# A change to a kernel

A Trainium2 kernel in Tile. Each change is traced through the code before it is run; then its result is given, and at the end why.

## The inputs

From the reference program:

~~~python
D_MODEL = 1024
BATCH = 1
SEQ = 512
DEPTH = 2
MLA_HEADS = 8
QK_NOPE_DIM = 64
QK_ROPE_DIM = 32
V_HEAD_DIM = 64
Q_LORA_RANK = 384
KV_LORA_RANK = 256
ROPE_THETA = 10000.0
Q_BLOCK = 128
MLA_WIDTH = MLA_HEADS * V_HEAD_DIM
POOL_WINDOWS = (2, 4, 8, 16)
POOL_GROUP_DIM = 64
POOL_WIDTH = len(POOL_WINDOWS) * POOL_GROUP_DIM
SG_HEADS = 4
SG_HEAD_DIM = 64
SG_WIDTH = SG_HEADS * SG_HEAD_DIM
SG_CHUNK = 128
D_MIX = MLA_WIDTH + POOL_WIDTH + SG_WIDTH
IN_COLS = Q_LORA_RANK + KV_LORA_RANK + QK_ROPE_DIM + POOL_WIDTH + 2 * SG_WIDTH
D_FF = -(-(8 * D_MODEL) // (3 * 256)) * 256
EPS = 1e-6
GRID_W = 64
CTX_LEN = 256
N_EVEN = (DEPTH + 1) // 2
N_ODD = DEPTH // 2
H_A = 4
DK_A = 128
DV_A = 128
H_B = 4
DK_B = 64
DV_B = 128
CONV_W = 3
CHUNK = 32
MIX_W = H_A * DV_A + H_B * DV_B
N_HEADS_C = 8
N_KV_C = 2
GROUP_C = N_HEADS_C // N_KV_C
HEAD_DIM = 128
AXIS_DIM = HEAD_DIM // 2
D_QKV_C = (N_HEADS_C + 2 * N_KV_C) * HEAD_DIM
D_FF_2 = ((8 * D_MODEL // 3 + 255) // 256) * 256
def setup_inputs(seed=0):
    out = dict(first_inputs(seed))
    for name, value in second_inputs(seed + 1).items():
        if name != "x":
            out[name + "_2"] = value
    return out
def setup_inputs(seed=0):
    import zlib
    import numpy as np
    out = dict(_drawn_inputs(seed))
    spreads = {}
    factors = {'q_norm': 8.0,
     'kv_norm': 6.834,
     'norm_g_2': 2.742,
     'hgrn_lb_2': 4.798,
     'ab_out_g_2': 8.0,
     'attn_qk_g_2': 8.0}
    for name, (base, spread) in spreads.items():
        noise = np.random.default_rng([zlib.crc32(name.encode()), seed]).standard_normal(out[name].shape)
        drawn = base * np.exp(spread * noise) if base else spread * noise
        out[name] = __import__('jax').numpy.asarray(drawn.astype(out[name].dtype))
    for name, factor in factors.items():
        out[name] = (out[name] * factor).astype(out[name].dtype)
    return out
~~~

## The kernel

This version passes the check below. Parts that the changes do not touch are left out, as marked.

~~~python
from contextlib import ExitStack
import numpy as np
import concourse.bass as bass
import concourse.tile as tile
from concourse import mybir
F32 = mybir.dt.float32
F32R = mybir.dt.float32r
I32 = mybir.dt.int32
AF = mybir.ActivationFunctionType
ALU = mybir.AluOpType
AX = mybir.AxisListType
PSUM = bass.MemoryType.PSUM
P = 128
S = 512
SC = 256
T2 = S + SC
KD = 8
NF = 22
EPS = 1e-6
WU = 1024
GROUPS = [2, 4, 4, 4, 4, 4]
XS = 14
RAW = 3
AHEAD = 300
def _cols(v):
    return np.ascontiguousarray(v.reshape(-1, P).T)
def _units(w, cols):
    kt = w.shape[0] // P
    wz = np.concatenate([w, np.zeros((w.shape[0], 1), w.dtype)], axis=1)
    out = []
    for c in cols:
        b = wz[:, np.asarray(c)].reshape(kt, P, -1).transpose(1, 0, 2)
        out.append(b.reshape(-1))
    return out
def _rng(a, n=P):
    return list(range(a, a + n))
def _down(w):
    out, f = [], 0
    for g in GROUPS:
        b = w[f * P:(f + g) * P].reshape(g, P, KD, P)
        for d in range(0, KD, 2):
            out.append(b[:, :, d:d + 2].transpose(1, 2, 0, 3).reshape(-1))
        f += g
    return out
OFF = {}
class _Units:
    def __init__(self, src):
        self.src, self.at, self.parts = src, 0, []
    def add(self, key, arrs):
        for n, b in enumerate(arrs):
            OFF[(self.src, key, n)] = self.at
            self.at += b.size
            self.parts.append(b.reshape(-1))
    def array(self):
        return np.concatenate(self.parts)
def _ffn(w, l, wg, wu, wd):
    g = _units(wg, [_rng(f * P) for f in range(NF)])
    u = _units(wu, [_rng(f * P) for f in range(NF)])
    d = _down(wd)
    f = 0
    for n, grp in enumerate(GROUPS):
        for _ in range(grp):
            w.add(("f", l, f), [g[f], u[f]])
            f += 1
        w.add(("d", l, n), d[4 * n:4 * n + 4])
# ... lines 66 to 113 left out
def _pack_second(i):
# ... lines 115 to 126 left out
    w.add("bv", _units(wi, [_rng(3072 + h * P) for h in range(4)]))
    w.add("gate", _units(wi, [_rng(1024 + h * P) for h in range(4)] + [_rng(3584 + h * P) for h in range(4)]))
    w.add("abo", _units(i["ab_w_out_2"][0], [_rng(d * P) for d in range(KD)]))
    def ffn(l):
        wf = i["ffn_w_in_2"][l]
        _ffn(w, l, wf[:, :NF * P], wf[:, NF * P:], i["ffn_w_out_2"][l])
# ... lines 133 to 176 left out
    same = (m[:, None] // 32) == (m[None, :] // 32)
# ... lines 178 to 182 left out
    tt = np.arange(S)
    ang = np.concatenate([(tt // 64).astype(np.float32)[None, :] * inv2[:, None],
                          (tt % 64).astype(np.float32)[None, :] * inv2[:, None]], axis=0).astype(np.float32)
    cs, sn = np.cos(ang).astype(np.float32), np.sin(ang).astype(np.float32)
    c["axl"] = np.concatenate([np.concatenate([cs, cs], 0), np.concatenate([sn, -sn], 0)], axis=1)
    c["cst"] = np.concatenate([np.eye(P, dtype=np.float32), col], axis=1)
    c["cnt"] = np.concatenate(cnt, axis=1)
    return c
def pack(i):
    i = {k: np.asarray(v) for k, v in i.items()}
    a = _pack_first(i)
    a.update(_pack_second(i))
    a.update(_constants())
    return a
class Banks:
    def __init__(self, *t):
        self.t = t
    def __getitem__(self, i):
        return self.t[i[1]][i[0], i[2]]
class Body:
    def __init__(self, tc, ctx, ap):
        self.tc, self.nc, self.ap = tc, tc.nc, ap
        nc = self.nc
        self.n = 0
        self.other = []
        self.side = []
        self.pre = []
        self.lo_eng = nc.vector
        pool = lambda name, bufs=1, **k: ctx.enter_context(tc.tile_pool(name=name, bufs=bufs, **k))
        self.pc = pool("const")
        self.pw = pool("weights", reuse_waits="tile")
        self.ps = pool("psum", space=PSUM, reuse_waits="tile")
        self.cst = self.pc.tile([P, 132], F32, tag="cst", name="cst")
        nc.sync.dma_start(self.cst, ap["cst"])
        self.ident = self.cst[:, 0:P]
        self.vec1 = self.pc.tile([P, 2 * NV1 + 8], F32, tag="vec1", name="vec1")
        nc.sync.dma_start(self.vec1, ap["vec1"])
        self.ones = self.pc.tile([P, P], F32, tag="ones", name="ones")
        nc.vector.memset(self.ones, 1.0)
        self.vec2 = self.pc.tile([P, NV2], F32, tag="vec2", name="vec2")
        nc.sync.dma_start(self.vec2, ap["vec2"])
        self.epsc = self.pc.tile([P, 1], F32, tag="epsc", name="epsc")
        nc.vector.memset(self.epsc, EPS)
        self.ada = [self.pc.tile([P, 48, 2], F32, tag=f"ada{l}", name=f"ada{l}") for l in range(2)]
        self.mod = [[self.pc.tile([P, 8, 2], F32, tag=f"mod{l}{j}", name=f"mod{l}{j}") for j in range(4)] for l in range(2)]
    def nm(self, s):
        self.n += 1
        return f"{s}_{self.n}"
    def wload(self, src, key, u=0, n=WU):
        nc = self.nc
        off = OFF[(src, key, u)]
        raw = self.pw.tile([P, WU], F32, tag="raw", bufs=RAW, name=self.nm("raw"))
        hi = self.pw.tile([P, WU], F32R, tag="whi", bufs=2, name=self.nm("whi"))
        lo = self.pw.tile([P, WU], F32R, tag="wlo", bufs=2, name=self.nm("wlo"))
        with self.tc.high_priority(offset=AHEAD):
            nc.sync.dma_start(raw[:, :n], self.ap[src][off:off + P * n].rearrange("(p n) -> p n", p=P))
            nc.scalar.activation(hi[:, :n], raw[:, :n], AF.Copy)
            self.lo_eng.tensor_tensor(lo[:, :n], raw[:, :n], hi[:, :n].bitcast(F32), ALU.subtract)
        return hi, lo
    def mm(self, out, ah, al, bh, bl, start, stop):
        t = self.nc.tensor
        t.matmul(out, ah, bh, start=start, stop=False, skip_group_check=True)
        t.matmul(out, ah, bl, start=False, stop=False, skip_group_check=True)
        t.matmul(out, al, bh, start=False, stop=stop, skip_group_check=True)
    def split(self, hi, lo, src):
        nc = self.nc
        nc.scalar.activation(hi, src, AF.Copy)
        nc.vector.tensor_tensor(lo, src, hi.bitcast(F32), ALU.subtract)
    def split_scaled(self, hi, lo, src, col):
        nc = self.nc
        nc.scalar.activation(hi, src, AF.Copy, scale=col)
        nc.vector.scalar_tensor_tensor(lo, src, col, hi.bitcast(F32), ALU.mult, ALU.subtract)
    def aux(self):
        return self.ps.tile([P, 512], F32, tag="b", bufs=8, name=self.nm("b"))
    def mmtile(self):
        return Banks(self.aux(), self.aux())
    def act(self, *a, **k):
        self.other.append(self.nc.scalar.activation(*a, **k).ins)
    def log_exp(self):
        if self.other:
            with ExitStack() as es:
                for ins in self.other[-16:]:
                    es.enter_context(self.tc.issue_after(ins))
                self.nc.scalar.preload_act_table_set("natural_log_exp_and_others")
            self.other = []
    def rstd(self, out, v, y, t):
        nc = self.nc
        self.log_exp()
        nc.scalar.activation(y, v, AF.Ln)
        nc.scalar.activation(y, y, AF.Exp, scale=-0.5)
        nc.vector.scalar_tensor_tensor(t, y, -0.5, y, ALU.mult, ALU.mult)
        nc.vector.tensor_tensor(t, t, v, ALU.mult)
        nc.vector.scalar_tensor_tensor(out, t, 1.5, y, ALU.add, ALU.mult)
    def load_x(self):
        for k in range(KD):
            self.nc.sync.dma_start(self.x[k], self.ap["xT"][k * P:(k + 1) * P, :])
    def feed1(self, k, gcol, h, sq, acc, c=slice(0, S)):
        nc = self.nc
        xs = self.x[k][:, c]
        if k == 0:
            nc.scalar.activation(acc[:, c], xs, AF.Square)
        else:
            t = sq.tile([P, S], F32, tag="sq", bufs=2, name=self.nm("sq"))
            nc.scalar.activation(t[:, c], xs, AF.Square)
            nc.gpsimd.tensor_tensor(acc[:, c], acc[:, c], t[:, c], ALU.add)
        if h is not None:
            self.split_scaled(h[k][0], h[k][1], xs, self.vec1[:, gcol + k:gcol + k + 1])
    def stats1(self, pool, acc, c=slice(0, S)):
        nc = self.nc
        ps = self.aux()
        nc.tensor.matmul(ps[:, c], self.ones, acc[:, c], start=True, stop=True)
        v = pool.tile([P, S], F32, tag="v1", bufs=1, name=self.nm("v1"))
        r = pool.tile([P, S], F32, tag="r1", bufs=1, name=self.nm("r1"))
        nc.vector.tensor_scalar(v[:, c], ps[:, c], 1.0 / 1024, EPS, ALU.mult, ALU.add)
        self.rstd(r[:, c], v[:, c], acc[:, c], r[:, c])
        return v, r
    def rope_table(self, pool):
# ... lines 300 to 303 left out
        pi = pt.tile([P, S], I32, tag="pi", name="pi")
        a = pt.tile([P, S], F32, tag="pa", name="pa")
        k = pt.tile([P, S], F32, tag="pk", name="pk")
        u = pt.tile([P, S], F32, tag="pu", name="pu")
# ... lines 308 to 324 left out
    def mixer1(self, l, h, acc):
# ... lines 326 to 328 left out
        p = es.enter_context(tc.tile_pool(name=f"mix{l}", bufs=1, reuse_waits="tile"))
        T = lambda tag, bufs=1, shape=(P, S), dt=F32: p.tile(list(shape), dt, tag=tag, bufs=bufs, name=self.nm(tag))
        R = lambda tag, bufs=1, shape=(P, S): T(tag, bufs, shape, F32R)
        W = S + 16
        X = lambda n=S, dt=F32: p.tile([P, W], dt, tag="t", bufs=XS, name=self.nm("t"))[:, :n]
        vcol = lambda n, j: self.vec1[:, vb + V1[n] + j:vb + V1[n] + j + 1]
        rc = T("rc", 1, (P, 8))
        def column(dst, src):
            ps = self.aux()
            for t in range(4):
                nc.tensor.matmul(ps[:, 2 * t:2 * t + 2], src[0:1, t * P:(t + 1) * P], self.ones[0:1, 0:2],
                                 start=(t == 0), stop=(t == 3), skip_group_check=True)
            nc.vector.tensor_copy(dst, ps[:, 0:8:2])
        def project(key, u):
            ps = self.aux()
            wh, wl = self.first or self.wload("w1", (key, l), u)
            self.first = None
            for k in range(KD):
                s = slice(k * P, (k + 1) * P)
                self.mm(ps, wh[:, s], wl[:, s], h[k][0], h[k][1], k == 0, k == KD - 1)
            return ps
        def lora(name, n, upto=None, hl=(), a=None):
            hl = list(hl)
            for j in range(len(hl), upto or n // P):
                ps = project(name, j)
                hi, lo = R(f"{name}h{j}"), R(f"{name}l{j}")
# ... lines 355 to 357 left out
                hl.append((hi, lo))
                if a is not None:
                    nc.gpsimd.tensor_tensor(q, q, a, ALU.add)
                a = q
            return hl, a
        def lora_norm(name, a, n):
            pst = self.aux()
            nc.tensor.matmul(pst, self.ones, a, start=True, stop=True)
            rr = T(f"{name}r")
            nc.vector.scalar_tensor_tensor(rr, pst, 1.0 / n, v1, ALU.mult, ALU.add)
            self.rstd(rr, rr, X(), X())
            return rr
# ... lines 370 to 413 left out
        def qprep(h_):
            wq = self.wkq
            ps = self.aux()
            for k in range(3):
                o = 256 + (h_ % 2) * 384 + k * P
                c = slice(o, o + P)
                self.mm(ps, wq[0][:, c], wq[1][:, c], cq[k][0], cq[k][1], k == 0, k == 2)
            qt = X()
            nc.vector.tensor_tensor(qt, ps, tq, ALU.mult)
            qh, ql = R("qh", 2), R("ql", 2)
            self.split(qh, ql, qt)
            qT[h_] = (qh, ql)
        def attend(h_, qp, po):
# ... lines 427 to 434 left out
            for q in range(2):
# ... lines 436 to 444 left out
                prs.append(pr)
            yield
            pth, ptl = R("pth", 2, (P, 4, 256)), R("ptl", 2, (P, 4, 256))
            for q, pr in enumerate(prs):
# ... lines 449 to 452 left out
                self.split(pth[:, :, s], ptl[:, :, s], pt.rearrange("p (k q) -> p k q", k=4))
            yield
            if qp == 0:
                po[h_] = self.aux()
            s = slice(qp * 256, qp * 256 + 256)
            c = slice(j * P, (j + 1) * P)
            for k in range(4):
                self.mm(po[h_][:, s], vh[:, k, c], vl[:, k, c], pth[:, k, :], ptl[:, k, :], k == 0 and qp == 0, k == 3)
            if qp == 1:
                o = slice(64 * hh, 64 * hh + 64)
                self.split(h[j][0][o], h[j][1][o], po.pop(h_)[o])
        def pooling():
            sm = T("wp", 1, (P, 2 * P))
# ... lines 466 to 485 left out
        def pooling_out(sm, dps):
            for j in range(2):
                ps = self.aux()
                nc.tensor.matmul(ps, sm[:, j * P:(j + 1) * P], dps[j], start=True, stop=True)
                self.split_scaled(h[4 + j][0], h[4 + j][1], ps, vcol("pool", j))
# ... lines 491 to 551 left out
        live = []
        for n in range(16 + 2):
            if n < 16:
                live.append(attend(n // 2, n % 2, po))
            for g in reversed(live[-3:]):
                next(g, None)
            if n > 1:
                next(fill, int)()
            if l == 1:
                self.ada_step(0)
# ... lines 562 to 578 left out
    def ffn1(self, p, h, acc, feed, l, half=None):
        nc = self.nc
        T = lambda tag, bufs: p.tile([P, S], F32, tag=tag, bufs=bufs, name=self.nm(tag))
        R = lambda tag: p.tile([P, S], F32R, tag=tag, bufs=8, name=self.nm(tag))
# ... lines 583 to 604 left out
        for gi, g in enumerate(GROUPS):
            last = gi == len(GROUPS) - 1
            while len(hid) < g + (not last):
                unit(f)
                f += 1
            if last and half:
                break
            for d in range(KD):
# ... lines 613 to 636 left out
    def run(self):
        nc, tc = self.nc, self.tc
        eb = ExitStack()
        pb = eb.enter_context(tc.tile_pool(name="blk1", bufs=1, side="right"))
        xall = pb.tile([P, KD, S], F32, tag="x", name="x")
        self.x = [xall[:, k, :] for k in range(KD)]
        self.bt = pb.tile([P, S], F32, tag="bt", name="bt")
        acc = pb.tile([P, S], F32, tag="acc", name="acc")
        ea = ExitStack()
        pa = ea.enter_context(tc.tile_pool(name="ha", bufs=1))
        ha = [(pa.tile([P, S], F32R, tag=f"hah{k}", name=f"hah{k}"), pa.tile([P, S], F32R, tag=f"hal{k}", name=f"hal{k}"))
              for k in range(KD)]
        es = ExitStack()
        p0 = es.enter_context(tc.tile_pool(name="start", bufs=1))
# ... lines 651 to 660 left out
        for l in range(2):
# ... lines 662 to 664 left out
            pf = ef.enter_context(tc.tile_pool(name=f"ffn{l}", bufs=1, reuse_waits="tile", side="right"))
            hb = [(pf.tile([P, S], F32R, tag=f"hbh{k}", name=f"hbh{k}"), pf.tile([P, S], F32R, tag=f"hbl{k}", name=f"hbl{k}"))
# ... lines 667 to 674 left out
    def ada_setup(self, p):
        nc = self.nc
        self.sc = self.pc.tile([P, 8, 32], F32, tag="adasc", name="adasc")
        nc.vector.memset(self.sc, 0.0)
        self.adag = [self.ada_steps(l) for l in range(2)]
        self.act(self.sc[:, :, 0:2], self.vec2[:, 0:16].rearrange("p (k s) -> p k s", s=2), AF.Silu)
    def ada_steps(self, l):
        nc = self.nc
        for q in range(6):
            ps = self.aux()
            for k in range(KD):
                raw = self.pw.tile([P, WU], F32, tag="raw", bufs=RAW, name=self.nm("raw"))
# ... lines 687 to 690 left out
                if k < KD - 1:
                    yield
            row = self.pc.tile([P, 256], F32, tag="adar", bufs=1, name=self.nm("adar"))
            nc.vector.tensor_copy(row, ps[:, 0:256])
            yield
            pt = self.aux()
            for i in range(2):
# ... lines 698 to 702 left out
            for s in range(2):
                nc.vector.tensor_tensor(dst[:, :, :, s], ptv[:, :, :, s], bias, ALU.add)
            yield
    def ada_step(self, l, n=1):
        for _ in range(n):
            next(self.adag[l], None)
    def ada_fold(self, l):
        nc = self.nc
        a = self.ada[l]
        for n, m in ((0, 1), (1, 2), (2, 4), (3, 5)):
            o = V2["ng"] + (l * 4 + n) * 8
            g = self.vec2[:, o:o + 8].unsqueeze(2).to_broadcast([P, 8, 2])
            src = a[:, m * 8:m * 8 + 8, :]
            if n in (0, 2):
                nc.vector.scalar_tensor_tensor(self.mod[l][n], src, 1.0, g, ALU.add, ALU.mult)
            else:
                nc.vector.tensor_tensor(self.mod[l][n], src, g, ALU.mult)
    def shift2(self, l, m):
        sh = self.ada[l][:, m * 8:m * 8 + 8, :]
        self.split(self.hh[:, :, SC:SC + 2], self.hl[:, :, SC:SC + 2], sh)
    def feed2(self, k, x, o, w, l, n, acc, tmp=None):
# ... lines 724 to 726 left out
        else:
            t = (tmp or self.T)()
            nc.scalar.activation(t[:, :w], x, AF.Square)
            nc.gpsimd.tensor_tensor(acc[:, o:o + w], acc[:, o:o + w], t[:, :w], ALU.add)
# ... lines 731 to 736 left out
    def stats2(self, acc, o, w, div=1024):
        nc = self.nc
        self.log_exp()
        for a in range(o, o + w, 256):
            ps = self.aux()
            nc.tensor.matmul(ps[:, :256], self.ones, acc[:, a:a + 256], start=True, stop=True)
            nc.scalar.activation(acc[:, a:a + 256], ps[:, :256], AF.Ln, scale=1.0 / div, bias=self.epsc)
        nc.scalar.activation(acc[:, o:o + w], acc[:, o:o + w], AF.Exp, scale=-0.5)
    SEG = ((0, SC + 2), (SC + 2, S))
    SEGL = ((SC, SC + 2), (2 * SC + 2, SC))
    def proj2(self, seg, key, u=0):
        if self.pre:
            return self.pre.pop(0)
        ps = self.mmtile()
        wh, wl = self.wload("w2", key, u)
        self.mm2(ps, wh, wl, 0, [(self.hh[:, k, :], self.hl[:, k, :]) for k in range(KD)], seg)
        return ps
    PART = ((0, 0, 0, SC + 2), (1, 0, SC + 2, SC), (1, SC, 2 * SC + 2, SC))
    PARTL = ((0, 0, SC, SC + 2), (1, 0, 2 * SC + 2, SC))
    def first2(self, parts, units, pend):
        t = self.nc.tensor
        ps = [self.mmtile() for _ in units]
        ws = [self.wload("w2", *u) for u in units]
        for (b, c, o, n), f in zip(parts, pend):
            for p, w in zip(ps, ws):
                for k in range(KD):
                    s = slice(k * P, (k + 1) * P)
                    for i, (x, y) in enumerate(((w[0], self.hh), (w[0], self.hl), (w[1], self.hh))):
                        t.matmul(p[:, b, c:c + n], x[:, s], y[:, k, o:o + n], start=(k == 0 and i == 0 and c == 0),
                                 stop=(k == KD - 1 and i == 2), skip_group_check=True)
                    self.tick()
            f()
        self.pre = ps
    def later(self, gen, delay):
        self.side.append([delay, gen])
    def tick(self):
        if self.side:
            self.side[0][0] -= 1
            if self.side[0][0] < 0 and next(self.side[0][1], self) is self:
                self.side.pop(0)
    def drain(self):
        while self.side:
            self.tick()
    def mm2(self, ps, wh, wl, off, xs, seg):
        t = self.nc.tensor
        n = len(xs)
        for k, (xh, xl) in enumerate(xs):
            s = slice(off + k * P, off + (k + 1) * P)
            for w, x, st, en in ((wh, xh, k == 0, False), (wh, xl, False, False), (wl, xh, False, k == n - 1)):
                for b, (o, w_) in enumerate(seg):
                    t.matmul(ps[:, b, :w_], w[:, s], x[:, o:o + w_], start=st, stop=en, skip_group_check=True)
            self.tick()
    def T(self, dt=F32):
        return self.ar.tile([P, self.width], dt, tag="t", bufs=self.nslots, name=self.nm("t"))
    def small(self, n):
        return self.ar.tile([P, n], F32, tag=f"small{n}", bufs=6, name=self.nm("sml"))
    def scaled(self, out, ps, r, bias=True):
        nc = self.nc
        nc.vector.tensor_tensor(out[:, 0:SC], ps[:, 0, 0:SC], r[:, 0:SC], ALU.mult)
        nc.vector.tensor_tensor(out[:, SC:T2], ps[:, 1, :], r[:, SC:T2], ALU.mult)
        b = self.small(2)
        nc.vector.tensor_copy(b, ps[:, 0, SC:SC + 2])
        return b
    def both(self, f):
        f(slice(0, SC), 1)
        f(slice(SC, T2), 0)
    def addb(self, t, b):
        self.both(lambda c, s: self.nc.scalar.activation(t[:, c], t[:, c], AF.Identity, bias=b[:, s:s + 1]))
    def tokens(self, out, src, eng):
        nc = self.nc
        for a, n in ((0, 2), (2, 4)):
            pt = self.aux()
            for t in range(n):
                nc.tensor.transpose(pt[:, t * P:(t + 1) * P], src[:, (a + t) * P:(a + t + 1) * P], self.ident)
            o = out[:, a:a + n, :]
            v = pt[:, :n * P].rearrange("p (t e) -> p t e", e=P)
            if eng == "v":
                nc.vector.tensor_copy(o, v)
            else:
                nc.scalar.activation(o, v, AF.Copy)
    def mixer_ab(self, r):
        nc = self.nc
        T = self.T
        c2 = lambda n, k: self.vec2[:, V2[n] + k:V2[n] + k + 1]
        lbv = self.vec2[:, V2["lb"]:V2["lb"] + 24].rearrange("p (d n h) -> p d n h", d=2, n=3)
        lb = self.ar.tile([P, 2, 6, 4], F32, tag="lb", name="lb")
# ... lines 823 to 825 left out
        le = self.ar.tile([P, 2, 3, 4], F32, tag="le", name="le")
# ... lines 827 to 835 left out
        G = slice(0, 64)
        H = slice(64, P)
# ... lines 838 to 846 left out
        ab = T()[G, :T2]
        nc.vector.scalar_tensor_tensor(ab, fg, -1.0, fg, ALU.mult, ALU.max)
        self.log_exp()
        nc.scalar.activation(ab, ab, AF.Exp, scale=-1.0)
        nc.scalar.activation(ab, ab, AF.Ln, bias=self.ones[G, 0:1])
        nc.vector.scalar_tensor_tensor(fg, fg, 0.0, ab, ALU.min, ALU.subtract)
        bc = T()[G, :T2]
        def resets(n, v0, v1):
            m = T()[:, :T2]
            nc.gpsimd.memset(m, v1)
            nc.gpsimd.memset(m[:, ::n], v0)
            return m
        rm, rx = resets(P, 0.0, 1.0), resets(P, -1e30, 0.0)
        ch = lambda t, n=P: t.rearrange("p (c n) -> p c n", n=n)
        def scan(out, mask, x, init, op0, op1):
            for d in range(2):
                q = slice(32 * d, 32 * d + 32)
                st = (1, -1)[d]
                nc.vector.tensor_tensor_scan(out[q, ::st], mask[q], x[q, ::st], init, op0, op1)
# ... lines 866 to 871 left out
        so = self.ar.tile([P, 12], F32, tag="so", name="so")
# ... lines 873 to 884 left out
        dm = self.dr.tile([2, 64, T2], F32, tag="dm", name="dm")
# ... lines 886 to 899 left out
        emc = self.ar.tile([P, 6, 64], F32, tag="emc", name="emc")
        def by_token():
            self.tokens(awc, aw, "v")
            pt = self.aux()
            for t in range(6):
                nc.tensor.transpose(pt[:, t * 64:(t + 1) * 64], em[:, t * P:(t + 1) * P], self.ident[G, 0:64])
            nc.vector.tensor_copy(emc, pt[:, :384].rearrange("p (t e) -> p t e", e=64))
            yield
        self.later(by_token(), 16)
        order = ((0, 1, 2, 3, 4, 5), (1, 0, 5, 4, 3, 2))
        bcm = lambda m, n: m.unsqueeze(1).to_broadcast([P, n, P])
        qk, gates, vaug, os_ = [], [], [], []
        def conv(j):
            ps = self.proj2(self.SEG, "bqk", j)
            z = T()
            b = self.small(2)
            nc.vector.tensor_copy(b, ps[:, 0, SC:SC + 2])
            nc.vector.memset(z[:, 0:1], 0.0)
            nc.vector.memset(z[:, SC + 1:SC + 2], 0.0)
            nc.vector.memset(z[:, T2 + 2:T2 + 3], 0.0)
            for o, w, bk, s in ((1, SC, 0, 1), (SC + 2, S, 1, 0)):
                nc.vector.tensor_tensor(z[:, o:o + w], ps[:, bk, 0:w], r[:, o - 1 - bk:o - 1 - bk + w], ALU.mult)
                nc.scalar.activation(z[:, o:o + w], z[:, o:o + w], AF.Identity, bias=b[:, s:s + 1])
            cv = T()
            n = T2 + 1
            nc.vector.tensor_scalar(cv[:, :n], z[:, 1:n + 1], c2("conv", 4 + j), None, ALU.mult)
            nc.vector.scalar_tensor_tensor(cv[:, :n], z[:, 0:n], c2("conv", j), cv[:, :n], ALU.mult, ALU.add)
            nc.vector.scalar_tensor_tensor(cv[:, :n], z[:, 2:n + 2], c2("conv", 8 + j), cv[:, :n], ALU.mult, ALU.add)
            o = T()
            self.act(o[:, 0:SC], cv[:, 0:SC], AF.Silu)
            self.act(o[:, SC:T2], cv[:, SC + 1:n], AF.Silu)
            qk.append(o)
# ... lines 932 to 935 left out
        vblk = self.ar.tile([P, 6, 4, P], F32, tag="vblk", name="vblk")
        nc.gpsimd.memset(vblk, 0.0)
        def hgrn_in(h):
            z, zb = [], []
            for d in range(2):
                t = T()
                zb.append(self.scaled(t, self.proj2(self.SEG, ("hg", h), d), r))
                z.append(t)
            sg, sn = [], []
            for d in range(2):
                nb = self.small(2)
                nc.vector.tensor_scalar(nb, zb[d], -1.0, None, ALU.mult)
                x, y = z[d], T()
                self.both(lambda c, s: self.act(y[:, c], z[d][:, c], AF.Sigmoid, bias=nb[:, s:s + 1], scale=-1.0))
                self.both(lambda c, s: self.act(x[:, c], z[d][:, c], AF.Sigmoid, bias=zb[d][:, s:s + 1]))
                sg.append(x)
                sn.append(y)
            self.log_exp()
            res = []
            for d in range(2):
                f = sg[d][:, :T2]
                nc.vector.tensor_scalar(f, f, omlb[:, d, h:h + 1], lbd[:, d, h:h + 1], ALU.mult, ALU.add)
                nc.scalar.activation(f, f, AF.Ln)
                bb = T()[:, :T2]
                sd = (1, -1)[d]
                nc.vector.tensor_tensor_scan(bb[:, ::sd], m32, f[:, ::sd], 0.0, ALU.mult, ALU.add)
                mid, last = ((15, 31), (16, 0))[d]
                b3 = ch(bb, 32)
                al = self.ar.tile([P, 24], F32, tag="al", bufs=4, name=self.nm("al"))
                lm = self.ar.tile([P, 24], F32, tag="lm", bufs=2, name=self.nm("lm"))
                nc.vector.tensor_tensor(lm, b3[:, :, last], b3[:, :, mid], ALU.subtract)
                nc.vector.tensor_copy(al, lm)
                if d == 0:
                    nc.vector.tensor_tensor(al[:, 0:23], lm[:, 0:23], b3[:, 1:24, mid], ALU.add)
                else:
                    nc.vector.tensor_tensor(al[:, 1:24], lm[:, 1:24], b3[:, 0:23, mid], ALU.add)
                    nc.vector.tensor_tensor(al[:, 0:1], lm[:, 0:1], b3[:, 23:24, mid], ALU.add)
                nc.scalar.activation(al, al, AF.Exp)
                bm = f
                nc.vector.tensor_tensor(ch(bm, 32), b3, b3[:, :, mid:mid + 1].to_broadcast([P, 24, 32]), ALU.subtract)
                e1 = bb
                nc.scalar.activation(e1, bm, AF.Exp)
                nc.scalar.activation(bm, bm, AF.Exp, scale=-1.0)
                kk = sn[d][:, :T2]
                nc.vector.scalar_tensor_tensor(kk, kk, omlb[:, d, h:h + 1], bm, ALU.mult, ALU.mult)
                res.append([e1, kk, None, al])
            q = T()
            self.addb(q, self.scaled(q, self.proj2(self.SEG, ("hg", h), 2), r))
            for d in range(2):
                nc.gpsimd.tensor_tensor(res[d][0], res[d][0], q[:, :T2], ALU.mult)
            vf = T()
            self.addb(vf, self.scaled(vf, self.proj2(self.SEG, ("hg", h), 3), r))
            return vf, res
        def hgrn_core(h, vf, res):
            v = T()[:, :T2].rearrange("p (t e) -> p t e", e=P)
            self.tokens(v, vf, "s")
            for c in range(4):
                s = slice(32 * c, 32 * c + 32)
                nc.vector.tensor_copy(vblk[s, :, c, :], v[s])
            yield
            for d in range(2):
                kt = T()[:, :T2].rearrange("p (t e) -> p t e", e=P)
                self.tokens(kt, res[d][1], "s")
                res[d][2] = kt
                yield
            am = []
            for d in range(2):
# ... lines 1003 to 1014 left out
                ab_ = lambda i, j: al[:, i:j].unsqueeze(2).to_broadcast([P, j - i, 32])
                if d == 0:
                    nc.gpsimd.tensor_tensor(q3[:, 1:24], q3[:, 1:24], ab_(0, 23), ALU.mult)
                else:
                    nc.gpsimd.tensor_tensor(q3[:, 0:23], q3[:, 0:23], ab_(1, 24), ALU.mult)
                    nc.gpsimd.tensor_tensor(q3[:, 23:24], q3[:, 23:24], ab_(0, 1), ALU.mult)
                yield
            o = T()[:, :T2].rearrange("p (t e) -> p t e", e=P)
            os_.append(o)
            st = [None, None]
            R = [None, None]
            po = [None, None]
            pu = [None, None]
            for i in range(6):
                for d in range(2):
                    kt = res[d][2]
                    t = order[d][i]
                    a, n = (0, 2) if t < 2 else (2, 4)
                    if i in (0, 2):
                        po[d] = self.aux()
                        for j in range(n):
                            nc.tensor.matmul(po[d][:, j * P:(j + 1) * P], am[d][:, a + j, :], v[:, a + j, :],
                                             start=(j == 0), stop=False, skip_group_check=True)
                    pu[d] = self.aux()
                    nc.tensor.matmul(pu[d], kt[:, t, :], vblk[:, t].rearrange("p c e -> p (c e)"), start=True, stop=True)
                    yield
                for cc in range(4):
                    for d in range(2):
                        q, al = res[d][0], res[d][3]
                        t = order[d][i]
                        a = 0 if t < 2 else 2
                        c = (cc, 3 - cc)[d]
                        g = t * 4 + c
                        u = pu[d][:, c * P:(c + 1) * P]
                        nr = self.ar.tile([P, P], F32, tag="hR", bufs=6, name=self.nm("hR"))
                        if R[d] is None:
                            nc.vector.tensor_copy(nr, u)
                        else:
                            nc.tensor.matmul(po[d][32 * c:32 * c + 32, (t - a) * P:(t - a + 1) * P],
                                             q[:, g * 32:(g + 1) * 32], R[d], start=False, stop=False, skip_group_check=True)
                            nc.vector.scalar_tensor_tensor(nr, R[d], st[d], u, ALU.mult, ALU.add)
                        R[d] = nr
                        st[d] = al[:, g:g + 1]
                    yield
                if i in (1, 5):
                    for d in range(2):
                        a, n = ((0, 2), (2, 4))[i // 5]
                        pv = po[d][:, :n * P].rearrange("p (t e) -> p t e", e=P)
                        if d == 0:
                            nc.scalar.activation(o[:, a:a + n, :], pv, AF.Copy)
                        else:
                            nc.vector.tensor_tensor(o[:, a:a + n, :], o[:, a:a + n, :], pv, ALU.add)
            norm(o)
        def values(h):
            vf = T()
            self.addb(vf, self.scaled(vf, self.proj2(self.SEG, "bv", h), r))
            va = T()[:, :780].rearrange("p (t e) -> p t e", e=130)
            nc.gpsimd.memset(va[:, :, P:P + 1], 1.0)
            vaug.append((vf, va))
        def weights(h):
            W = []
            for d in range(2):
                n = d * 32 + h
                w = T()[:, :T2]
                nc.sync.dma_start(w, dm[0, n:n + 1].partition_broadcast(P).rearrange("q o s -> q (o s)"))
                nc.gpsimd.tensor_tensor(ch(w), bcm(self.madd[:, d * P:(d + 1) * P], 6), ch(w), ALU.subtract)
                self.log_exp()
                for t in range(6):
                    nc.scalar.activation(w[:, t * P:(t + 1) * P], w[:, t * P:(t + 1) * P], AF.Exp, bias=awc[:, t, n:n + 1])
                W.append(w)
            return W
        pairs = {}
        def mlstm_pair(j):
            kt = T()[:, :T2].rearrange("p (t e) -> p t e", e=P)
            self.tokens(kt, qk[2 + j], "s")
            qw, dec = [], []
            for d in range(2):
                w = T()[:, :T2]
                for hh in range(2):
                    n = d * 32 + 2 * j + hh
                    nc.sync.dma_start(w[64 * hh:64 * hh + 64], dm[1, n:n + 1].partition_broadcast(64).rearrange("q o s -> q (o s)"))
                de = self.small(6)
                nc.vector.tensor_copy(de, ch(w)[:, :, (127, 0)[d]])
                nc.vector.scalar_tensor_tensor(w, qk[j][:, :T2], 0.125, w, ALU.mult, ALU.mult)
                qw.append(w)
                dec.append(de)
            pairs[j] = kt, qw, dec
        first_seen = lambda a, d: (a < 4) == (d == 0)
        def mlstm_head(h):
            j, hh = h // 2, h % 2
            W = weights(h)
            if hh == 0:
                mlstm_pair(j)
                yield
            kt, qw, dec = pairs[j]
            vf, va = vaug[h]
            self.tokens(va[:, :, 0:P], vf, "s")
            yield
            rows = slice(64 * hh, 64 * hh + 64)
            o = T()[:, :T2].rearrange("p (t e) -> p t e", e=P)
            os_.append(o)
            for a, n in ((0, 2), (2, 4)):
                ps = self.aux()
                for t in range(n):
                    c = slice((a + t) * P, (a + t + 1) * P)
                    nc.tensor.matmul(ps[:, t * P:(t + 1) * P], qk[2 + j][rows, c], qk[j][rows, c], start=(t == 0),
                                     stop=(t == n - 1), skip_group_check=True)
                c = slice(a * P, (a + n) * P)
                for d in range(2):
                    nc.vector.scalar_tensor_tensor(W[d][:, c], ps[:, :n * P], 0.125, W[d][:, c], ALU.mult, ALU.mult)
                yield
            kw = []
            for d in range(2):
                x = T()[:, :384].rearrange("p (t e) -> p t e", e=64)
                n = 64 + d * 32 + h
                nc.gpsimd.tensor_tensor(x, kt[:, :, 64 * hh:64 * hh + 64], awc[:, :, n:n + 1].to_broadcast([P, 6, 64]), ALU.mult)
                kw.append(x)
            yield
            C = [None, None]
            po = [None, None]
            den = [self.small(6), self.small(6)]
            for i in range(6):
                for d in range(2):
                    t = order[d][i]
                    a = t // 2 * 2
                    if i % 2 == 0:
                        po[d] = self.aux()
                        for n in range(2):
                            nc.tensor.matmul(po[d][:, n * 130:n * 130 + 129], W[d][:, (a + n) * P:(a + n + 1) * P],
                                             va[:, a + n, 0:129], start=(n == 0), stop=False, skip_group_check=True)
                    if C[d] is not None:
                        nc.tensor.matmul(po[d][:, (t - a) * 130:(t - a) * 130 + 129], qw[d][rows, t * P:(t + 1) * P],
                                         C[d][rows, 0:129], start=False, stop=False, skip_group_check=True)
                    if i < 5:
                        pu = self.aux()
                        nc.tensor.matmul(pu[rows, 0:129], kw[d][:, t, :], va[:, t, 0:129], start=True, stop=True)
                        nC = self.ar.tile([P, 130], F32, tag="mC", bufs=4, name=self.nm("mC"))
                        if C[d] is None:
                            nc.vector.tensor_copy(nC[rows, 0:129], pu[rows, 0:129])
                        else:
# ... lines 1155 to 1157 left out
                    if i % 2 == 1:
# ... lines 1159 to 1164 left out
                        for q in range(2):
# ... lines 1166 to 1168 left out
                            else:
                                nc.vector.scalar_tensor_tensor(o[:, a + q, :], pv[:, q, 0:P], s, o[:, a + q, :], ALU.mult, ALU.add)
                yield
            norm(o)
        def gate(j):
            t = T()
            gates.append((t, self.scaled(t, self.proj2(self.SEG, "gate", j), r)))
        def gate_act(js):
            for j in js:
                t, b = gates[j]
                f = AF.Silu if j < 4 else AF.Sigmoid
                self.both(lambda c, s: self.act(t[:, c], t[:, c], f, bias=b[:, s:s + 1]))
        def norm(o):
            sq = T()[:, :T2].rearrange("p (t e) -> p t e", e=P)
            nc.gpsimd.tensor_tensor(sq, o, o, ALU.mult)
            ss = self.small(6)
            nc.vector.tensor_reduce(ss, sq, AX.X, ALU.add)
            self.log_exp()
            nc.scalar.activation(ss, ss, AF.Ln, scale=1.0 / P, bias=self.epsc)
            nc.scalar.activation(ss, ss, AF.Exp, scale=-0.5)
            nc.vector.tensor_tensor(o, o, ss.unsqueeze(2).to_broadcast([P, 6, P]), ALU.mult)
        def finish(h):
            for a, n in ((0, 2), (2, 4)):
                pt = self.aux()
                for t in range(n):
                    nc.tensor.transpose(pt[:, t * P:(t + 1) * P], os_[h][:, a + t, :], self.ident)
                c = slice(a * P, (a + n) * P)
                g = gates[h][0][:, c]
                nc.vector.scalar_tensor_tensor(g, pt[:, :n * P], c2("og", h), g, ALU.mult, ALU.mult)
                hc = (slice(0, SC), slice(SC + 2, T2 + 2))[a // 2]
                self.split(self.hh[:, h, hc], self.hl[:, h, hc], g)
        for h in range(4):
            self.later(hgrn_core(h, *hgrn_in(h)), 24 if h == 0 else 0)
        for j in range(4):
            conv(j)
        for h in range(2):
            values(h)
            self.later(mlstm_head(h), 0)
        for h in range(2):
            gate(h)
        values(2)
        self.later(mlstm_head(2), 0)
        for h in range(2, 4):
            gate(h)
        gate_act(range(4))
        values(3)
        self.later(mlstm_head(3), 0)
        for h in range(4, 8):
            gate(h)
        gate_act(range(4, 8))
        self.drain()
        for h in range(8):
            finish(h)
        return [(self.hh[:, h, :], self.hl[:, h, :]) for h in range(8)]
    SEGM = ((0, SC), (SC + 2, S))
    def post(self, ys, off, o, w, acc, mod, feed):
        nc = self.nc
        self.stats2(acc, o, w)
        for k in range(KD):
            x = self.xr[:, k, o - self.xo:o - self.xo + w]
            y = ys[k][:, o - off:o - off + w]
            eng = nc.vector if k % 2 else nc.gpsimd
            eng.tensor_tensor(y, y, acc[:, o:o + w], ALU.mult)
            for a in range(0, w, SC):
                s = int(o + a < SC)
                c = slice(a, a + SC)
                nc.vector.scalar_tensor_tensor(x[:, c], y[:, c], mod[:, k, s:s + 1], x[:, c], ALU.mult, ALU.add)
            feed(k, x, o, w)
        yield
    def residual(self, o):
        es = ExitStack()
        p = es.enter_context(self.tc.tile_pool(name=self.nm("xr"), bufs=1, side="right", reuse_waits="tile"))
        self.xr = p.tile([P, KD, T2 - o], F32, tag="xr", name=self.nm("xr"))
        self.xo = o
        return es
    def sumsq(self, k, y, acc):
        nc = self.nc
        if k == 0:
            nc.scalar.activation(acc, y, AF.Square)
        else:
            t = self.T()[:, :y.shape[1]]
            nc.scalar.activation(t, y, AF.Square)
            nc.gpsimd.tensor_tensor(acc, acc, t, ALU.add)
    def sums(self, wh, wl, off, xs, o, w):
# ... lines 1253 to 1255 left out
        for k, (xh, xl) in enumerate(xs):
            s = slice(off + k * P, off + (k + 1) * P)
            for i, (a, x) in enumerate(((wh, xh), (wh, xl), (wl, xh))):
                for b in range(0, w, SC):
                    c = o + b + (0, 2)[o + b >= SC]
                    t.matmul(ps[:, b:b + SC], a[:, s], x[:, c:c + SC], start=(k == 0 and i == 0 and b == 0),
                             stop=(k == n - 1 and i == 2), skip_group_check=True)
            self.tick()
        return ps[:, :w]
    def out2(self, key, mix, parts, off, acc, post):
        nc = self.nc
        ys = [None] * KD
        for o, w in parts:
            for d in range(KD):
                wh, wl = self.wload("w2", key, d)
                ps = self.sums(wh, wl, 0, mix, o, w)
                if ys[d] is None:
                    ys[d] = self.T()
                y = ys[d][:, o - off:o - off + w]
                nc.scalar.activation(y, ps, AF.Copy)
                self.sumsq(d, y, acc[:, o:o + w])
            self.later(post(ys, o, w), 3)
    def ffn2(self, l, r, seg, lat, parts, acc, post):
        nc = self.nc
# ... lines 1280 to 1312 left out
        for gi, g in enumerate(GROUPS):
            last = gi == len(GROUPS) - 1
            while len(hid) < g + (not last):
                unit(f)
                f += 1
# ... lines 1318 to 1333 left out
            del hid[:g]
        if not lat:
            self.ada_step(1, 99)
            self.ada_fold(1)
            self.shift2(1, 0)
        for o, w in parts:
            for d in range(0, KD, 2):
                wh, wl = self.wload("w2", ("d", l, gi), d // 2, 2 * g * P)
                for i in range(2):
# ... lines 1343 to 1346 left out
                    self.sumsq(k, y, acc[:, o:o + w])
            self.later(post(ys, o, w), 3)
    def mixer_c(self, r):
        nc = self.nc
        T = self.T
        tile_ = lambda tag, n, bufs, dt=F32: self.ar.tile([P, n], dt, tag=tag, bufs=bufs, name=self.nm(tag))
# ... lines 1353 to 1356 left out
        def squares(z, w):
            sqs = []
            for c in range(0, w, 512):
                m = min(512, w - c)
                sq = T()
                nc.scalar.activation(sq[:, :m], z[:, c:c + m], AF.Square)
                sqs.append(sq)
            return sqs
        def headnorm(z, sqs, w, n):
            for c, sq in zip(range(0, w, 512), sqs):
                m = min(512, w - c)
                ps = self.aux()
                nc.tensor.matmul(ps[:, :m], self.ones, sq[:, :m], start=True, stop=True)
                rs = T()
                nc.scalar.activation(rs[:, :m], ps[:, :m], AF.Ln, scale=1.0 / P, bias=self.epsc)
                nc.scalar.activation(rs[:, :m], rs[:, :m], AF.Exp, scale=-0.5)
                nc.vector.scalar_tensor_tensor(z[:, c:c + m], z[:, c:c + m], gq(n), rs[:, :m], ALU.mult, ALU.mult)
        def rope(z):
            m = T()
            nc.vector.tensor_tensor(m[0:64], z[64:P], sin[64:P], ALU.mult)
            nc.vector.tensor_tensor(m[64:P], z[0:64], sin[0:64], ALU.mult)
            nc.gpsimd.tensor_tensor(z, z, cos, ALU.mult)
            nc.vector.tensor_tensor(z, z, m, ALU.add)
        ks, vs, qs = [], [], []
        late = []
        def lag(f):
            late.append(f)
            if len(late) > 1:
                late.pop(0)()
        def kproj(n):
            ps = self.proj2(self.SEG, "ck", n)
            z = tile_("z", T2, 5)
            self.addb(z, self.scaled(z, ps, r))
            sqs = squares(z, T2)
            hi, lo = tile_(f"kh{n}", T2, 1, F32R), tile_(f"kl{n}", T2, 1, F32R)
            ks.append((hi, lo))
            def rest():
                headnorm(z, sqs, T2, 1)
                rope(z[:, SC:])
                self.split(hi, lo, z)
            lag(rest)
# ... lines 1398 to 1403 left out
            def rest():
                for a, m in ((0, 2), (2, 4)):
                    pt = self.aux()
                    for t in range(m):
                        nc.tensor.transpose(pt[:, t * P:(t + 1) * P], z[:, (a + t) * P:(a + t + 1) * P], self.ident)
                    c = slice(a * P, (a + m) * P)
                    self.split(hi[:, c], lo[:, c], pt[:, :m * P])
# ... lines 1411 to 1422 left out
            def rest():
                headnorm(z, sqs, S, 0)
                rope(z)
                self.split(hi, lo, z)
# ... lines 1427 to 1429 left out
        def attend(h, qp):
            (kh, kl), (vh, vl), (qh, ql) = ks[h // 4], vs[h // 4], qs[h]
            prs = []
            for q in range(2):
# ... lines 1434 to 1453 left out
                prs.append(pr)
                yield
            pth, ptl = tile_("pth", 6 * 256, 2, F32R), tile_("ptl", 6 * 256, 2, F32R)
            pth, ptl = (x.rearrange("p (k q) -> p k q", q=256) for x in (pth, ptl))
            for q, pr in enumerate(prs):
                for a in (0, 3):
# ... lines 1460 to 1463 left out
                    self.split(pth[:, a:a + 3, c], ptl[:, a:a + 3, c], pt[:, :384].rearrange("p (k q) -> p k q", k=3))
                yield
            s = slice(qp * 256, qp * 256 + 256)
            if qp == 0:
                po[h] = self.aux()
            for k in range(6):
                c = slice(k * P, (k + 1) * P)
                self.mm(po[h][:, s], vh[:, c], vl[:, c], pth[:, k, :], ptl[:, k, :], k == 0 and qp == 0, k == 5)
            if qp == 1:
                hc = slice(SC + 2, T2 + 2)
                self.split(self.hh[:, h, hc], self.hl[:, h, hc], po.pop(h))
        for n in range(2):
            kproj(n)
# ... lines 1477 to 1480 left out
        live = []
        for n in range(2 * 16 + 3):
            if n % 2 == 0 and n < 32:
                live.append(attend(n // 4, n // 2 % 2))
            for g in reversed(live[-3:]):
                next(g, None)
            if n in (0, 2):
                qproj(6 + n // 2)
            if n == 3:
                late.pop(0)()
        return [(self.hh[:, h, :], self.hl[:, h, :]) for h in range(8)]
    def arena(self, name, slots, width=780):
        es = ExitStack()
        self.ar = es.enter_context(self.tc.tile_pool(name=name, bufs=1, reuse_waits="tile"))
        self.nslots = slots
        self.width = width
        return es
    def second_begin(self):
        nc, tc = self.nc, self.tc
        self.e2 = ExitStack()
        pb = self.e2.enter_context(tc.tile_pool(name="blk2", bufs=1, reuse_waits="tile"))
        self.dr = self.e2.enter_context(tc.tile_pool(name="dram", bufs=1, space=bass.MemoryType.DRAM))
        self.hh = pb.tile([P, KD, T2 + 2], F32R, tag="hh", name="hh")
        self.hl = pb.tile([P, KD, T2 + 2], F32R, tag="hl", name="hl")
        self.accs = [pb.tile([P, T2], F32, tag=f"acc{i}", name=f"acc2{i}") for i in range(2)]
# ... lines 1506 to 1508 left out
        p = es.enter_context(tc.tile_pool(name="ctx0", bufs=1, reuse_waits="tile"))
        for k in range(KD):
            c = p.tile([P, SC], F32, tag="cx", bufs=2, name=self.nm("cx"))
            nc.sync.dma_start(c, self.ap["ctxT"][k * P:(k + 1) * P, :])
            self.feed2(k, c, 0, SC, 0, 0, self.accs[0], lambda: p.tile([P, SC], F32, tag="cs", bufs=1, name=self.nm("cs")))
        self.shift2(0, 0)
        es.close()
    def second(self, xall, pf, hb, acc, ef, eb):
        nc, tc = self.nc, self.tc
        n0, na = self.accs
        spill = self.dr.tile([P, KD, S], F32, tag="xd", bufs=2, name="xd0"), self.dr.tile([P, KD, S], F32, tag="xd", bufs=2, name="xd1")
        norm = lambda o: lambda: self.stats2(n0, o, SC)
        norms = [norm(o) for o in (0, SC, 2 * SC)]
        def leave(o):
            c = slice(o, o + SC)
            v, r = self.stats1(pf, acc, c)
            for k in range(KD):
                xs = self.x[k][:, c]
                nc.vector.scalar_tensor_tensor(xs, xs, self.vec1[:, 2 * NV1 + k:2 * NV1 + k + 1], r[:, c], ALU.mult, ALU.mult)
                self.feed2(k, xs, SC + o, SC, 0, 0, n0, lambda: pf.tile([P, S], F32, tag="sq", bufs=2, name=self.nm("sq")))
            yield
        self.ffn1(pf, hb, acc, lambda k, c: self.feed1(k, 0, None, pf, acc, c), 1, lambda o: self.later(leave(o), 3))
        self.first2(self.PART, (("bg", 0), (("hg", 0), 0)), norms)
        self.drain()
# ... lines 1533 to 1537 left out
        self.madd = self.ar.tile([P, 256], F32, tag="madd", name="madd")
        nc.sync.dma_start(self.madd, self.ap["madd"])
        self.msk = self.ar.tile([P, 256], I32, tag="msk", name="msk")
# ... lines 1541 to 1583 left out
OUT = ("outT", (1024, S))
def body(tc, ap, out):
    with ExitStack() as ctx:
        b = Body(tc, ctx, ap)
        b.out = out
        with tc.manual_schedule(engines={mybir.EngineType.PE}):
            b.run()
def kernel(**inputs):
    import concourse.bacc as bacc
    from concourse.bass_utils import run_bass_kernel_spmd
    arrays = pack(inputs)
    nc = bacc.Bacc("TRN2", target_bir_lowering=False, num_devices=1)
    ap = {n: nc.dram_tensor(n, a.shape, mybir.dt.from_np(a.dtype), kind="ExternalInput").ap()
          for n, a in arrays.items()}
    out = nc.dram_tensor(OUT[0], OUT[1], F32, kind="ExternalOutput").ap()
    with tile.TileContext(nc, schedule_with_timeline_sim=True) as tc:
        body(tc, ap, out)
    r = run_bass_kernel_spmd(nc, [arrays], core_ids=[0])
    return np.ascontiguousarray(r.results[0][OUT[0]].T).reshape(1, S, 1024)
~~~

## The check

Each version is built for the chip and then run in the instruction-level simulator with its race detector on. The run must end, and the outputs must be finite and agree with the reference within bounds. A version can fail by a data race, a semaphore race, a deadlock, NaN or inf, wrong values, a read of memory that it has not written, or a refusal by the build. The simulator fills memory that was never written with NaN and refuses most reads of bytes that still belong to an earlier tile. Tile gives a tile its slot at its first write; tiles of one tag take their slots in the order in which the code first writes them, while other ready work may be reordered; a deadlock over slots is found when the kernel is built.

## Change 1, to the kernel above

~~~diff
--- before.py
+++ after.py
@@ -205,7 +205,8 @@
         nc = self.nc
         self.n = 0
         self.other = []
-        self.side = []
+        self.side = [[], []]
+        self.beat = 0
         self.pre = []
         self.lo_eng = nc.vector
         pool = lambda name, bufs=1, **k: ctx.enter_context(tc.tile_pool(name=name, bufs=bufs, **k))
@@ -767,15 +768,18 @@
                     self.tick()
             f()
         self.pre = ps
-    def later(self, gen, delay):
-        self.side.append([delay, gen])
+    def later(self, gen, delay, q=0):
+        self.side[q].append([delay, gen])
     def tick(self):
-        if self.side:
-            self.side[0][0] -= 1
-            if self.side[0][0] < 0 and next(self.side[0][1], self) is self:
-                self.side.pop(0)
+        self.beat += 1
+        for q in (0, 1):
+            side = self.side[q]
+            if side and (q == 0 or self.beat % 2 == 0 or not self.side[0]):
+                side[0][0] -= 1
+                if side[0][0] < 0 and next(side[0][1], self) is self:
+                    side.pop(0)
     def drain(self):
-        while self.side:
+        while self.side[0] or self.side[1]:
             self.tick()
     def mm2(self, ps, wh, wl, off, xs, seg):
         t = self.nc.tensor
@@ -1197,22 +1201,17 @@
                 nc.vector.scalar_tensor_tensor(g, pt[:, :n * P], c2("og", h), g, ALU.mult, ALU.mult)
                 hc = (slice(0, SC), slice(SC + 2, T2 + 2))[a // 2]
                 self.split(self.hh[:, h, hc], self.hl[:, h, hc], g)
-        for h in range(4):
+        for h in range(3):
             self.later(hgrn_core(h, *hgrn_in(h)), 24 if h == 0 else 0)
         for j in range(4):
             conv(j)
-        for h in range(2):
+        self.later(hgrn_core(3, *hgrn_in(3)), 0)
+        for h in range(4):
             values(h)
-            self.later(mlstm_head(h), 0)
-        for h in range(2):
-            gate(h)
-        values(2)
-        self.later(mlstm_head(2), 0)
-        for h in range(2, 4):
+            self.later(mlstm_head(h), 0, 1)
+        for h in range(4):
             gate(h)
         gate_act(range(4))
-        values(3)
-        self.later(mlstm_head(3), 0)
         for h in range(4, 8):
             gate(h)
         gate_act(range(4, 8))
~~~

### Trace

1. The diff, hunk by hunk.
 - `self.side` becomes two lists and `self.beat` counts ticks.
 - `later` takes a queue index `q=0`. `tick` steps queue 0 on every beat, and queue 1 on even beats or when queue 0 is empty. `drain` runs until both are empty.
 - In `mixer_ab`, `hgrn_in(3)` moves behind the four `conv`. All four `values` and the `mlstm_head` generators (now on queue 1) come before the gates. This touches the order of first writes of tags "b" (PSUM, 8 bufs), "t", "small2", "small6" and the weights' "raw", "whi" and "wlo", and where those of "al", "lm", "hR" and "mC" fall among them.

2. Queue mechanics: do all callers still fit? `post`, `leave` and `by_token` call `later(gen, delay)` and land in queue 0. Both loops test the lists themselves, and `side[0][0] -= 1` acts on the first entry of the chosen list. An exhausted generator returns the default `self` and is popped. No unconverted use of `self.side` is printed. This part closes.

3. Are producers emitted before consumers? `mlstm_head(0)` reads `awc`, `dm`, `qk` and `vaug[0]`. `by_token` is first in queue 0 with delay 16, so it is gone early. The convs precede the `values`, and `vaug.append` runs before its `later`. `pairs[1]` is set by head 2, before head 3 on the same queue. `os_` needs a closer look: `finish(h)` indexes `os_[h]`, and `gates[h]` and `c2("og", h)` expect hgrn heads 0..3 first.

4. Order of `os_.append`. hgrn appends after its `am` part; mlstm head 0 appends in its third step. Each `mm2` gives 8 ticks. `hgrn_in(0)` has 3 unprefetched projections (24 ticks), since `first2` supplies one. Then `hgrn_in(1)` covers 25–56, `hgrn_in(2)` 57–88, the convs 89–120, `hgrn_in(3)` 121–152, the values 153–184 and the gates 185–248. hgrn head 0 starts near tick 49. A head takes about 1+2+2 steps plus 6·(2+4)=36 plus the closing one, about 42 (lines 1003–1014 are left out and may add a few). So head 1 spans roughly 91–133, head 2 133–175, head 3 175–217. mlstm head 0 is queued at tick 160, takes steps at 162, 164, 166, and appends `o` at about 166. hgrn head 3 appends at about 180. So `os_` would plausibly be h0, h1, h2, m0, h3, ..., pairing entries 3 and 4 with the wrong gate and gain, a wrong-value candidate. Whether anything is met earlier remains open.

5. PSUM slots during that overlap. `aux` has `bufs=8`, one bank each, so eight live tiles is the limit. PE is under `manual_schedule`, hence PE work stays in code order. Live tiles by source:
 - a running `proj2`: `mmtile()` is two banks, both written before the first `tick` and read only after the last matmul of `mm2`;
 - `hgrn_core` in its i loop: `po[0]`, `po[1]` across i=0..1 and i=2..5, and `pu[0]`, `pu[1]` from their matmuls until `cc=3`. That is four;
 - `mlstm_head` in its i loop: `po[0]`, `po[1]` from even i to odd i, plus a `pu` in each d when `i < 5`. At d=1 that is three.
 The sum is 2+4+3 = 9 against 8. The former single queue reached 2+4 or 2+3.

6. Do these meet? mlstm head 0 takes about 12 steps (162–184), then head 1 takes steps from about 186: weights, scores and kw use five, or four without the pair's extra yield. Its i loop lies near beats 194–206. hgrn head 3's i loop lies near 180–217, and `gate` projections fill 185–248. A shift of several ticks from left-out yields leaves the overlap; head 0's i loop (172–182) and later heads offer further meetings.

7. Can one of the eight be freed without later PE work? The projection's two need further `mm2` matmuls, except at the tick after the last `k`. The `po` tiles of both generators take later matmuls (`start=False`). The `pu` of mlstm d=0 is read at once by VectorE, so it is free and already left out of the nine. That leaves hgrn's `pu`, whose readers `scalar_tensor_tensor(nr, R[d], st[d], u, ...)` are VectorE work and might run ahead.

8. Running ahead is limited by "hR", `bufs=6`. Each R is also read by the next cc's PE matmul, so its slot returns only after that matmul.
 - After hgrn's `cc=1` step: 2 R live, four more for cc 2 and 3, total 6. This fits, and `pu` can be freed. So the claim that any nine deadlock is too strong.
 - After `cc=0`: 2 live plus 6 needed (cc 1..3) = 8. The cc=3 writes wait for a matmul that PE has queued behind the mlstm `pu` matmul. `pu[0]` and `pu[1]` stay held.
 - After `pu[1]`: even more are needed, same result.

9. Does an mlstm step fall behind one of those two phases? hgrn's cycle is 6 beats: pu0, pu1, cc0, cc1, cc2, cc3. mlstm steps on even beats, after queue 0's step of that beat, so it sees either {pu0, cc0, cc2} or {pu1, cc1, cc3}. Each set holds one blocking phase, met every third mlstm step. The steps i=0..4 all allocate `pu`, so five consecutive steps within one hgrn i loop contain a blocking one. At that point, unless the tick is the one after the projection's last `k`, PE's matmul into the d=1 `pu` waits for a bank; every bank waits for PE work behind that matmul, or for "hR" slots that need such work. The cycle is closed.

10. Remaining tags. "small6": `dec` 2, `den` 2, a norm's `ss` from each queue: up to 6 of 6. "small2": four gate biases until `gate_act(range(4))`, within 6. "mC": two old and two new, 4 of 4. "al": hgrn_in(3) comes later than before, which relaxes it. "t": four `vaug` pairs now live early, but `nslots` is in left-out lines, so no total is formed.

11. Races: Tile orders the new interleaving through its tile tracking, and the generators have separate PSUM tiles. The Trainium skill says that the TensorE completes matmuls in program order; in the cycle in step 9 a later matmul cannot pass the waiting one because PE is under `manual_schedule`.

12. Weighing: the wrong pairing in step 4 shows only in outputs. The slot cycle is found at build, before any value exists, and rests on printed lines apart from possible yields in left-out parts, which would shift but not remove the overlap. The forecast is a deadlock over PSUM slots while hgrn head 3, an mlstm head and a projection run together.

Verdict before the run: it deadlocks (chance of passing: 7 in 100).

### Result

The version deadlocked.

~~~text
DeadlockException: Deadlock detected!
Tile whi_2446_13462 (needed by I-13465, InstActivation from kernel.py::240) is waiting for a slot of tag 'whi' of pool 'weights' (bufs=2); all of that tag's slots are held by whi_2365_13111, whi_2408_13285.
Tile raw_2554_13963 (needed by I-13966, InstDMACopy from kernel.py::239) is waiting for a slot of tag 'raw' of pool 'weights' (bufs=3); all of that tag's slots are held by raw_2445_13461, raw_2473_13600, raw_2514_13797.
Tile hR_2387_13207 (needed by I-13209, InstTensorScalarPtr from kernel.py::1059) is waiting for a slot of tag 'hR' of pool 'ab' (bufs=6); all of that tag's slots are held by hR_2369_13135, hR_2370_13138, hR_2379_13163, hR_2380_13166, hR_2381_13175, hR_2382_13178.
Tile b_2377_13153 (needed by I-13154, InstMatmult from kernel.py::1154) is waiting for a slot of tag 'b' of pool 'psum' (bufs=8); all of that tag's slots are held by b_2356_13092, b_2357_13097, b_2362_13108, b_2363_13109, b_2367_13122, b_2368_13127, b_2373_13143, b_2376_13150.
If the tiles on a line above must be live at the same time, raise bufs= for their tag or give some of them another tag.
  line 1598, in kernel: with tile.TileContext(nc, schedule_with_timeline_sim=True) as tc:
~~~

## Trying a fix

Steps 5 to 9 hold: `b_2377`, the mlstm `pu` at 1154, is the ninth bank against `bufs=8`, and `hR_2387` at 1059 cannot free hgrn's `pu` pair, `b_2357` and `b_2368`. The repair needs one bank fewer. Step 4's `os_` order is mended too.

~~~diff
--- before.py
+++ after.py
@@ -913,5 +913,5 @@
         order = ((0, 1, 2, 3, 4, 5), (1, 0, 5, 4, 3, 2))
         bcm = lambda m, n: m.unsqueeze(1).to_broadcast([P, n, P])
-        qk, gates, vaug, os_ = [], [], [], []
+        qk, gates, vaug, os_ = [], [], [], [None] * 8
         def conv(j):
             ps = self.proj2(self.SEG, "bqk", j)
@@ -1025,5 +1025,5 @@
                 yield
             o = T()[:, :T2].rearrange("p (t e) -> p t e", e=P)
-            os_.append(o)
+            os_[h] = o
             st = [None, None]
             R = [None, None]
@@ -1117,5 +1117,5 @@
             rows = slice(64 * hh, 64 * hh + 64)
             o = T()[:, :T2].rearrange("p (t e) -> p t e", e=P)
-            os_.append(o)
+            os_[4 + h] = o
             for a, n in ((0, 2), (2, 4)):
                 ps = self.aux()
@@ -1151,6 +1151,7 @@
                                          C[d][rows, 0:129], start=False, stop=False, skip_group_check=True)
                     if i < 5:
-                        pu = self.aux()
-                        nc.tensor.matmul(pu[rows, 0:129], kw[d][:, t, :], va[:, t, 0:129], start=True, stop=True)
+                        pu = po[d][:, 260:390]
+                        nc.tensor.matmul(pu[rows, 0:129], kw[d][:, t, :], va[:, t, 0:129], start=(i % 2 == 1), stop=True,
+                                         skip_group_check=True)
                         nC = self.ar.tile([P, 130], F32, tag="mC", bufs=4, name=self.nm("mC"))
                         if C[d] is None:
~~~

`po` uses columns below 260, so `pu` fits behind it and the peak becomes 2+4+2 = 8. At even `i` its bits are clear after `po`'s start; at odd `i` its own start clears them after `po`'s last matmul, leaving the data. `os_` goes by head. The main risk is tag "t": four early `vaug` pairs overlap hgrn head 3, and `nslots` is not printed. Left-out readers of `po` and `pu` are a smaller one. Chance of passing: 62 in 100.

The patched version passed the check.

The run confirms that eight banks and the slots of the other tags, tag "t" with its unprinted `nslots` among them, suffice, and that the left-out readers accept the shared tile; it ran only in the simulator, not on a chip. The patch cures the deadlock and keeps both queues. It gives up the separate bank of mlstm's `pu`, whose VectorE reads and TensorE writes now take turns with those of `po[d]`. The `os_` hunks were not tested alone.

## Why change 1 failed

Tiles that wait for PE work still to come must fit in `bufs` at every point of the manual PE order. The rule comes from the code and the message. Before the change one queue ran the generators one after another, so an hgrn core and an mlstm head never held banks together, and a projection beside them brought the peak to 2+4 or 2+3.

That queue also kept `os_` in head order, because every hgrn core appended before any mlstm head.

On a chip. The build stops while the instructions are being ordered, so no program exists and nothing reaches a chip.

The trace in hindsight. The forecast of a deadlock was right, and steps 5, 8 and 9 decided it. The block fell in step 8's phase "After `cc=0`".

Steps 5, 7 and 9 count too much at odd `i`, so "Steps 5 to 9 hold" in the section on the fix is too broad. At odd `i`, `po[0]` of the mlstm head has had its last matmul before the `pu` matmul of `d=0`, and no printed matmul behind that one is needed to free it. The head then needs two banks that wait for PE work, which makes eight and not nine. Nine are needed only at even `i`, at `d=1`. Step 9's conclusion stands all the same, as the message shows: with a blocking phase at every third step, one of `i=0`, `i=2` and `i=4` meets it when the three fall within one hgrn i loop.

The beats in steps 4 and 6, and "hgrn head 3" in step 12, rest partly on what was assumed of left-out lines; the message does not name the head.

Step 4's `os_` order was never run: the build stopped first, and the patched version stores each head's output at its own index. The tags left open in step 10, "t" among them, did not stop the patched version, which keeps the same order of projections and both queues.

To carry over. When generators that hold PSUM tiles across yields are made to interleave, add their held banks to the running projection's and compare with `bufs`. Then check whether each held bank's release needs matmuls later in the manual PE order, including through the slots of an SBUF tag such as "hR". Give results that generators store an index of their own, not a place in an append order.
